# A change to a kernel

A Trainium2 kernel in raw Bass. Each change is traced through the code before it is run; then its result is given, and at the end why.

## The inputs

From the reference program:

~~~python
D_MODEL = 1024
BATCH = 1
SEQ = 256
DEPTH = 1
D_MIX = D_MODEL
HEAD_DIM = 64
MLSTM_HEADS = (D_MIX // 2) // HEAD_DIM
MOBA_HEADS = (D_MIX // 2) // HEAD_DIM
MLSTM_WIDTH = MLSTM_HEADS * HEAD_DIM
MOBA_WIDTH = MOBA_HEADS * HEAD_DIM
MLSTM_CHUNK = 128
CONV_WIDTH = 4
MOBA_BLOCK = 256
MOBA_TOPK = 3
MOBA_Q_CHUNK = 64
N_EXPERTS = 32
TOP_K = 4
D_FF = D_MODEL
SWIGLU_LIMIT = 7.0
SWIGLU_ALPHA = 1.702
PLE_DIM = 256
RMS_EPS = 1e-6
PROJ_COLS = 4 * MLSTM_WIDTH + 2 * MLSTM_HEADS + 3 * MOBA_WIDTH
kernel_name = "hymba_mlstm_moba_moe_block"
_drawn_inputs = setup_inputs
def setup_inputs(seed: int = 0) -> dict:
    key = jax.random.key(seed)
    ks = jax.random.split(key, 24)
    L = DEPTH
    def nrm(k, shape, scale):
        return jax.random.normal(k, shape, jnp.float32) * scale
    return {
        "x": nrm(ks[0], (BATCH, SEQ, D_MODEL), 1.0),
        "p": nrm(ks[1], (DEPTH, BATCH, SEQ, PLE_DIM), 1.0),
        "mix_norm_g": 1.0 + nrm(ks[2], (L, D_MODEL), 0.02),
        "w_in": nrm(ks[3], (L, D_MODEL, PROJ_COLS), D_MODEL ** -0.5),
        "conv_w": nrm(ks[4], (L, CONV_WIDTH, 2 * MLSTM_WIDTH), CONV_WIDTH ** -0.5),
        "conv_b": nrm(ks[5], (L, 2 * MLSTM_WIDTH), 0.02),
        "igate_b": nrm(ks[6], (L, MLSTM_HEADS), 0.1),
        "fgate_b": jnp.linspace(3.0, 6.0, MLSTM_HEADS, dtype=jnp.float32) + nrm(ks[7], (L, MLSTM_HEADS), 0.1),
        "mlstm_head_g": 1.0 + nrm(ks[8], (L, MLSTM_HEADS, HEAD_DIM), 0.02),
        "q_norm_g": 1.0 + nrm(ks[9], (L, HEAD_DIM), 0.02),
        "k_norm_g": 1.0 + nrm(ks[10], (L, HEAD_DIM), 0.02),
        "w_out": nrm(ks[11], (L, D_MIX, D_MODEL), D_MIX ** -0.5),
        "ffn_norm_g": 1.0 + nrm(ks[12], (L, D_MODEL), 0.02),
        "w_router": nrm(ks[13], (L, D_MODEL, N_EXPERTS), D_MODEL ** -0.5),
        "b_router": nrm(ks[14], (L, N_EXPERTS), 0.01),
        "w_gate_up": nrm(ks[15], (L, N_EXPERTS, D_MODEL, 2 * D_FF), D_MODEL ** -0.5),
        "b_gate_up": nrm(ks[16], (L, N_EXPERTS, 2 * D_FF), 0.02),
        "w_down": nrm(ks[17], (L, N_EXPERTS, D_FF, D_MODEL), D_FF ** -0.5),
        "b_down": nrm(ks[18], (L, N_EXPERTS, D_MODEL), 0.02),
        "ple_norm_g": 1.0 + nrm(ks[19], (L, D_MODEL), 0.02),
        "w_ple_gate": nrm(ks[20], (L, D_MODEL, D_MODEL), D_MODEL ** -0.5),
        "w_ple_proj": nrm(ks[21], (L, PLE_DIM, D_MODEL), PLE_DIM ** -0.5),
    }
def setup_inputs(seed=0):
    import zlib
    import numpy as np
    out = dict(_drawn_inputs(seed))
    spreads = {}
    factors = {'igate_b': 64.0,
     'q_norm_g': 4.822,
     'b_gate_up': 5.928,
     'b_down': 6.833,
     'ple_norm_g': 46.166}
    for name, (base, spread) in spreads.items():
        noise = np.random.default_rng([zlib.crc32(name.encode()), seed]).standard_normal(out[name].shape)
        drawn = base * np.exp(spread * noise) if base else spread * noise
        out[name] = __import__('jax').numpy.asarray(drawn.astype(out[name].dtype))
    for name, factor in factors.items():
        out[name] = (out[name] * factor).astype(out[name].dtype)
    return out
~~~

## The kernel

This version passes the check below. Parts that the changes do not touch are left out, as marked.

~~~python
from contextlib import ExitStack
import concourse.bass as bass
from concourse import mybir
F32 = mybir.dt.float32
I32 = mybir.dt.int32
U32 = mybir.dt.uint32
ALU = mybir.AluOpType
ACT = mybir.ActivationFunctionType
AX = mybir.AxisListType
P = 128
EPS = 1e-6
LIMIT = 7.0
# ... lines 13 to 18 left out
def hybrid_layer(nc, x, p, mix_norm_g, w_in, conv_w, conv_b, igate_b, fgate_b, mlstm_head_g, q_norm_g,
                 k_norm_g, w_out, ffn_norm_g, w_router, b_router, w_gate_up, b_gate_up, w_down, b_down,
                 ple_norm_g, w_ple_gate, w_ple_proj, out):
    S, D = x.shape[1:]
# ... lines 23 to 25 left out
    K = D // P
    TT = S // P
# ... lines 28 to 79 left out
    with ctx:
        def sb(name, shape, dt=F32):
            return ctx.enter_context(nc.sbuf_tensor(name, shape, dt))
        def sem(name):
            return ctx.enter_context(nc.semaphore(name))
        hu = ctx.enter_context(nc.psum_tensor("hu", [P, 4, NB], F32))
# ... lines 86 to 88 left out
        ident = sb("ident", [P, P])
# ... lines 90 to 105 left out
        early = arena[:, TT * D:]
        stat = sb("stat", [P, 64])
        keep = stat[:, 40:41]
# ... lines 109 to 140 left out
        gpart = num_xg[:, 0:S]
# ... lines 142 to 152 left out
        expo, dmat, smat = (early[:, i * 2 * TRI:(i + 1) * 2 * TRI].rearrange("p (a b) -> p a b", a=2) for i in range(3))
        decays = early[:, 0:2 * 2 * TRI].rearrange("p (a b) -> p a b", a=4)
        w_r = early[:, 6 * TRI + S:6 * TRI + 2 * S].rearrange("p (k e) -> p k e", k=K)
        before, ones = (early[:, 6 * TRI + 4 * S + i * P:6 * TRI + 4 * S + (i + 1) * P] for i in range(2))
        arow, mrow, negm, negmt, zrow = (early[0:H, 6 * TRI + i * S:6 * TRI + (i + 1) * S] for i in range(5))
        xg = num_xg[:, VX:VX + K * P].rearrange("p (k s) -> p k s", k=K)
        onehot = num_xg[:, NB:NB + S].rearrange("p (t e s) -> p t e s", t=TT, e=2)
        gatesT = num_xg[64:64 + E, NB + S:NB + 2 * S]
        ghot = early[:, 0:2 * S].rearrange("p (t e r s) -> p t e r s", t=TT, e=2, r=2)
        ghotT = early[:, 2 * S:4 * S].rearrange("p (e t) -> p e t", e=2)
        junk = early[:, 2816:2816 + NB]
        x2T = num_xg[:, 0:K * S].rearrange("p (t k s) -> p t k s", t=TT, k=K)
        lpart = early[:, 2048:2048 + S]
        eq = early[:, 2304:2304 + S].rearrange("p (t e k) -> p t e k", t=TT, e=E)
        xg0 = early[:, 2048:2048 + K * P].rearrange("p (k s) -> p k s", k=K)
        out_s = [num_xg[:, 0:NB], early[:, 4 * S:4 * S + NB]]
        pT = ple_s[:, TT - 1, D - NB:D].rearrange("p (k s) -> p k s", s=S)
        lin2 = ring[:, X3_SLOT, 0:TT * D].rearrange("p (t d) -> p t d", t=TT)
        y_junk = early[:, 2560:2560 + NB]
# ... lines 172 to 177 stand in the diff
        count_consts = sem("count_consts")
        x_loaded = [sem(f"x_loaded{t}") for t in range(TT)]
        wr_loaded = sem("wr_loaded")
        rows_loaded = sem("rows_loaded")
        mix_loaded = sem("mix_loaded")
# ... lines 183 to 189 stand in the diff
        wo_half = sem("wo_half")
        half_added = sem("half_added")
        total_ps = sem("total_ps")
        ring_full = [sem(f"ring_full{i}") for i in range(RING)]
        chunk_done = sem("chunk_done")
        job_ps = sem("job_ps")
        gpart_ps = sem("gpart_ps")
        gpart_ready = sem("gpart_ready")
        ss_ready = sem("ss_ready")
        sum_ready = sem("sum_ready")
        part_summed = sem("part_summed")
        root_warm = sem("root_warm")
        root_ready = sem("root_ready")
        rstd_ready = sem("rstd_ready")
        post_act = sem("post_act")
# ... lines 205 to 344 left out
        def done_job(j, ins):
            ins.then_inc(chunk_done if last_of_chunk(j) else job_ps, 1)
# ... lines 347 to 352 left out
            return pair + 1 + (pair >= NEXT_PAIR)
        def gathers(pair):
            return 2 + 2 * selections(pair - 1) if pair else 2
        QUAD_BANKS = [hu[:, 2, :], hu[:, 3, :], po[:, 0, :], po[:, 1, :]]
        def moe_slot(m):
            return arena[:, 0:4096] if SLOT_OF[m] == X_SLOT else ring[:, SLOT_OF[m], :]
        def gated(expert):
            return num_xg[:, VX:VX + NB] if expert == E - 1 else early[:, 3072:3072 + NB]
        X3_BANKS = [po[:, 1, :], hu[:, 0, :], hu[:, 2, :], hu[:, 3, :]]
        LAST_BANKS = [aux[:, 0, :], aux[:, 1, :], hu[:, 1, :], po[:, 0, :]]
        FIN = [(0, 0, NB), (1, 0, NB), (2, 0, NB), (3, 0, NB // 2), (3, NB // 2, NB)]
        def fin_bank(q, lo, hi):
            return (po[:, 1, :] if lo else LAST_BANKS[q])[:, lo:hi]
        def out_bank(q, lo):
            return po[:, 0, :] if lo else hu[:, q, :]
# ... lines 368 to 373 stand in the diff
        def _(sp):
            sp.dma_start(xt[:, 0, :], x_src[:, 0, :]).then_inc(x_loaded[0], 16)
            def load(n, dst, src):
                if n >= 6:
                    sp.wait_ge(chunk_done, n - 6 + 1)
                sp.dma_start(dst, src).then_inc(ring_full[PRE_SLOT[n]], 16)
            for k, loaded in ((0, first_loaded), (2, second_loaded), (4, third_loaded)):
                sp.dma_start(slot(0, NB, K)[:, k:k + 2, :], w_in_k[:, k:k + 2, SECTIONS[0]:SECTIONS[0] + NB]).then_inc(loaded, 16)
            sp.dma_start(xt[:, 1, :], x_src[:, 1, :]).then_inc(x_loaded[1], 16)
            load(0, slot(0, NB, K)[:, 6:K, :], w_in_k[:, 6:K, SECTIONS[0]:SECTIONS[0] + NB])
            sp.wait_ge(zero_ready, 2)
            sp.dma_start(w_if[:, :, 0:2 * H], w_in_k[:, :, IG:IG + 2 * H]).then_inc(small_loaded, 16)
            for n in range(1, len(SECTIONS)):
                load(n, slot(n, NB, K), w_in_k[:, :, SECTIONS[n]:SECTIONS[n] + NB])
                if n == 5:
                    sp.dma_start(pt_in[:], p_src).then_inc(late_loaded, 16)
                    sp.dma_start(g_head[:], mlstm_head_g[0].rearrange("h d -> (h d)")
                                 .rearrange("(o n) -> o n", o=1).to_broadcast([P, W])).then_inc(late_loaded, 16)
                    sp.dma_start(g_perm[:], ffn_norm_g[0].rearrange("(q k) -> q k", k=K)).then_inc(late_loaded, 16)
                    sp.dma_start(brb[:], b_router.to_broadcast([P, E])).then_inc(late_loaded, 16)
# ... lines 394 to 400 left out
            sp.dma_start(negbc.rearrange("p h s -> p (h s)"), negm_d.rearrange("h s -> (h s)").rearrange("(o n) -> o n", o=1)
                         .to_broadcast([P, H * S])).then_inc(negbc_loaded, 16)
# ... lines 403 to 504 left out
        def _(pool):
# ... lines 506 to 509 left out
            g.memset(ident[:], 0.0).then_inc(zero_ready, 1)
            g.memset(sel_part[:], 0.0).then_inc(zero_ready, 1)
            pool.wait_ge(zero_ready, 4)
            g.affine_select(out=ident[:], in_=ident[:], compare_op=ALU.not_equal, fill=1.0, base=0,
# ... lines 514 to 538 left out
            def mask_decay(h):
                pool.wait_ge(dmat_ready, h + 1)
                d = decays[:, h % 4, :].rearrange("p (b s) -> p b s", b=3)[:, 0:3:2, :]
                g.tensor_tensor(d, d, tri[:].rearrange("p (o s) -> p o s", o=1).to_broadcast([P, 2, P]),
                                ALU.mult).then_inc(dmask_ready, 1)
            def head_squares(grp):
                pool.wait_ge(post_step, POST * grp + 4)
                c = grp * S
                g.tensor_tensor(hm[:, :, W + c:W + c + S], hm[:, :, c:c + S], hm[:, :, c:c + S], ALU.mult)\
                 .then_inc(post_sq, 1)
            def output_gain(tt):
                pool.wait_ge(og_ready, tt + 1)
                g.tensor_tensor(og[:, tt, :], og[:, tt, :], g_head[:], ALU.mult).then_inc(ogg_ready, 1)
# ... lines 552 to 568 left out
            g.tensor_tensor(w_r[:], w_r[:], cols[:, :, 9:10].to_broadcast([P, K, E]), ALU.mult).then_inc(wr_ready, 1)
        @block.tensor
        def _(pe):
            mm = nc.tensor.matmul
# ... lines 573 to 584 left out
            def job(j):
                n = JOB_CHUNK[j]
                bank = hu[:, j % 2, :]
                if j >= 2:
                    evacuated(j - 2)
                if JOB_CHUNK[j - 1] != n:
                    wait_chunk(pe, n)
                if j < J_QK or j >= J_V:
                    tt = j % 2
                    for k in range(K):
                        last = mm(bank, hT[:, k, tt * P:(tt + 1) * P], slot(n, NB, K)[:, k, :],
                                  start=(k == 0), stop=(k == K - 1))
                else:
                    ct = (j - J_QK) % 4
                    for k in range(K):
                        last = mm(bank[:, 0:S], slot(n, NB, K)[:, k, ct * P:(ct + 1) * P], hT[:, k, :],
                                  start=(k == 0), stop=(k == K - 1))
                done_job(j, last)
            def w_out_part(q, ks, lo=0, hi=NB):
                tt, b = divmod(q, HALVES)
                bank = out_bank(q, lo)
                for k in ks:
                    n = CHUNK_WO_B if k >= 4 else CHUNK_WO_A
                    last = mm(bank[:, lo:hi], mixT[:, k, tt * P:(tt + 1) * P],
                              slot(n, D, 4)[:, k % 4, b * NB + lo:b * NB + hi], start=(k == 4), stop=(k == 3))
                return last
            def keep_warm(bank, count):
                for j in range(count):
                    tr(bank[:, j % 4 * P:(j % 4 + 1) * P], ident[:], ident[:])
            pe.wait_ge(zeros_ready, 1)
            for j in range(7):
                mm(hu[:, 1, j % 4 * P:(j % 4 + 1) * P], zeros, zeros, start=True, stop=True)
            pe.wait_ge(const_ready, 2)
            def raw_transposes(tt):
                pe.wait_ge(x_loaded[tt], 16)
                for k in range(K):
                    last = tr(QUAD_BANKS[2 * tt + k // 4][:, (k % 4) * P:(k % 4 + 1) * P], xt[:, tt, k:D:K], ident[:])
                    if k % 4 == 3:
                        last.then_inc(xT_ps, 1)
            def raw_job(tt, ks):
                for k in ks:
                    last = mm(hu[:, tt, :], rawT[:, k, tt * P:(tt + 1) * P], slot(0, NB, K)[:, k, :], start=(k == 0),
                              stop=(k == K - 1), skip_group_check=True)
                return last
            raw_transposes(0)
            for k in range(4):
                pe.wait_ge(hT_act, k + 1)
                if k == 0:
                    pe.wait_ge(first_loaded, 16)
                elif k == 2:
                    pe.wait_ge(second_loaded, 16)
                raw_job(0, [k])
            pe.wait_ge(hT_dve, 1)
            pe.wait_ge(third_loaded, 16)
            raw_job(0, range(4, 6))
# ... lines 640 to 649 stand in the diff
            for k in range(K):
                c = 32 * (k % 4)
                last = mm(aux[c:c + 32, 1, 0:S], w_if[:, k, :], rawT[:, k, :], start=(k < 4), stop=(k >= 4),
                          skip_group_check=True)
            last.then_inc(gpart_ps, 1)
            pe.wait_ge(rows_loaded, 16 * 8)
# ... lines 656 to 668 stand in the diff
                    pe.wait_ge(bqT_ready, i - 1)
                elif i == 0:
                    pe.wait_ge(gate_step, GATE_STEPS)
                for j in range(4):
                    last = tr(aux[:, i % 2, j * P:(j + 1) * P], normed[:, i % 2, j * P:(j + 1) * P], ident[:])
                last.then_inc(normT_ps, 1)
# ... lines 675 to 687 stand in the diff
            job(5)
            def head_rows(h):
                return slice(DH * (h % 2), DH * (h % 2) + DH)
            def moba_scores(i):
                if i == 0:
                    pe.wait_ge(bqT_ready, 4)
                else:
                    pe.wait_ge(bias_ready, 2 * i)
                for tt, (lo, hi) in enumerate(((0, P), (P, TRI))):
                    for h in (2 * i, 2 * i + 1):
                        r = head_rows(h)
                        q, k = bqT[r, h // 2, :], bqT[r, 4 + h // 2, :]
                        last = mm(po[:, h % 2, lo:hi], q[:, tt * P:(tt + 1) * P], k[:, 0:hi - lo], start=True, stop=True)
                last.then_inc(bscore_ps, 1)
            def moba_transposes(h):
# ... lines 703 to 708 left out
                for b in range(3):
                    last = tr((aux[:, 0, :] if h % 2 else hu[:, 2, :])[:, b * P:(b + 1) * P],
                              smat[:, h % 2, b * P:(b + 1) * P], ident[:])
                last.then_inc(pnT_ps, 1)
            def moba_values(i):
# ... lines 714 to 719 left out
                for tt, (lo, hi) in enumerate(((0, S), (S, TRI))):
                    for h in (2 * i, 2 * i + 1):
                        last = mm(bank[head_rows(h), tt * P:S], vb[:, tt, h * DH:(h + 1) * DH], dmat[:, h % 2, lo:hi],
# ... lines 723 to 725 left out
            for i in range(H // 2):
                job(J_QK + 2 * i)
                if i:
                    moba_values(i - 1)
                job(J_QK + 2 * i + 1)
# ... lines 731 to 734 left out
            def mlstm_scores(i):
# ... lines 736 to 741 left out
                for lo in (0, P):
                    for h in (2 * i, 2 * i + 1):
                        r = head_rows(h)
                        q, k = qkT[r, h // 2, :], qkT[r, 4 + h // 2, :]
                        last = mm(po[:, h % 2, 2 * lo:2 * lo + S - lo], k[:, lo:lo + P], q[:, lo:S], start=True, stop=True)
                last.then_inc(mscore_ps, 1)
            def mlstm_num(h):
# ... lines 749 to 757 left out
                mm(bank[:, 0:n], s[:, 0:P], vx[:, 0, h, :], start=True, stop=True)
                mm(bank[:, n:2 * n], s[:, P:S], vx[:, 0, h, :], start=True, stop=False)
                mm(bank[:, n:2 * n], s[:, S:TRI], vx[:, 1, h, :], start=False, stop=True).then_inc(num_ps, 1)
            def output_transposes(grp, bank):
                pe.wait_ge(hm_ready, grp + 1)
                for j in range(2):
                    for tt in range(TT):
                        c = grp * S + j * P
                        last = tr(bank[:, j * S + tt * P:j * S + (tt + 1) * P], hm[:, tt, c:c + P], ident[:])
                last.then_inc(hmT_ps, 1)
            job(J_V)
            moba_values(H // 2 - 1)
            job(J_V + 1)
            mlstm_scores(0)
            job(J_O)
# ... lines 773 to 775 left out
            job(J_O + 1)
# ... lines 777 to 803 left out
            def quad_transposes(q, bank, js=range(4)):
                for j in js:
                    last = tr(bank[:, j * P:(j + 1) * P], quad(xt, q)[:, j * P:(j + 1) * P], ident[:])
                last.then_inc(xq_ps, 1)
            def logit_parts(tt, ks=range(K)):
                for k in ks:
                    c = 32 * (k % 4)
                    last = mm(aux[c:c + E, tt, 0:P], w_r[:, k, :], x2T[:, tt, k, :], start=(k < 4),
                              stop=(k >= 4), skip_group_check=True)
                return last
            def logits(tt):
                pe.wait_ge(lpart_ready, tt + 1)
                mm(aux[:, tt, P:P + E], lpart[:, tt * P:(tt + 1) * P], sel_part[:], start=True, stop=True).then_inc(logit_ps, 1)
            def gather_part(tt, ks):
                for k in ks:
                    last = mm(hu[:, 2 + k // 4, (k % 4) * P:(k % 4 + 1) * P], h2[:, tt, k * P:(k + 1) * P],
# ... lines 820 to 822 left out
            def counts_here():
# ... lines 824 to 826 left out
                mm(po[:, 0, 0:E], before[:], mask[:, 0, :], start=True, stop=True).then_inc(pos_ps, 1)
            def totals(tt):
                return mm(po[:, 0, 2 * E:3 * E], ones[:], mask[:, tt, :], start=(tt == 0), stop=(tt == 1), skip_group_check=True)
# ... lines 830 to 856 left out
            mm(po[:, 1, 0:E], ones[:], mask[:, 0, :], start=True, stop=False, skip_group_check=True)
# ... lines 858 to 863 left out
            mm(po[:, 1, 0:E], before[:], mask[:, 1, :], start=False, stop=True, skip_group_check=True).then_inc(pos_ps, 1)
# ... lines 865 to 870 left out
            def gather_half(c, bank):
                for k in range(4 * c, 4 * c + 4):
                    for tt in range(TT):
                        last = mm(bank[:, (k % 4) * P:(k % 4 + 1) * P], h2[:, tt, k * P:(k + 1) * P],
                                  onehot[:, tt, :, :].rearrange("p e s -> p (e s)"), start=(tt == 0), stop=(tt == TT - 1))
                last.then_inc(xg_ps, 1)
            def scatter_expert(q, e, bank, more=False):
                tt, n = divmod(q, HALVES)
                r = slice(n * SLOTS, (n + 1) * SLOTS)
                return mm(bank, ghotT[r, e, tt * P:(tt + 1) * P], out_s[e][r, :], start=(e == 0), stop=(e == 1 and not more))
            def scatter(tt, biases):
# ... lines 882 to 884 left out
                if biases:
                    for n in range(HALVES):
                        last = mm(aux[:, n, :], gatesT[:, tt * P:(tt + 1) * P], bias[64:64 + E, n * NB:(n + 1) * NB],
                                  start=False, stop=True)
                last.then_inc(scatter_ps, 1)
            def embedding_transposes():
                pe.wait_ge(late_loaded, LATE)
                for k in range(PLE // P):
                    for tt in range(TT):
                        last = tr(aux[:, 1, k * S + tt * P:k * S + tt * P + P], pt_in[:, tt, k * P:(k + 1) * P], ident[:])
                last.then_inc(pT_ps, 1)
            def ple(q):
                tt, n = divmod(q, HALVES)
                for k in range(PLE // P):
                    last = mm(aux[:, n, :], pT[:, k, tt * P:(tt + 1) * P], w_pp[:, k, n * NB:(n + 1) * NB],
                              start=(k == 0), stop=(k == PLE // P - 1))
                last.then_inc(ple_ps, 1)
            def expert_rows(part, expert):
                return sel_part[32 * part:32 * part + E, expert:expert + 1].to_broadcast([E, SLOTS])
            def up_bias(e, expert, first):
                for b in range(2):
                    for n in range(HALVES):
                        mm(hu[n * SLOTS:(n + 1) * SLOTS, 2 * e + b, :], expert_rows(b, expert),
                           bias[32 * b:32 * b + E, n * NB:(n + 1) * NB], start=first, stop=False, skip_group_check=True)
            def up_block(e, rows_of, w, k, first, halves=range(2)):
                for b in halves:
                    for n in range(HALVES):
                        o = k % 2 * 2 * D + b * D + n * NB
                        last = mm(hu[n * SLOTS:(n + 1) * SLOTS, 2 * e + b, :], rows_of[:, k, e * SLOTS:(e + 1) * SLOTS],
                                  w[:, o:o + NB], start=first, stop=(k == K - 1), skip_group_check=True)
                return last
            def act_transposes(expert):
                for f in range(4):
                    last = tr(po[:, 1, f * P:(f + 1) * P], gated(expert)[:, f:NB:4], ident[:])
                last.then_inc(actT_ps, 1)
            def gate_rows():
                for tt in range(TT):
                    last = mm(aux[64:64 + E, 0, tt * P:(tt + 1) * P], gates[:, tt, :], ident[:], start=True, stop=True)
                last.then_inc(gatesT_ps, 1)
            def ghot_transposes():
                for e in range(2):
                    for tt in range(TT):
                        last = tr(po[:, 1, e * S + tt * P:e * S + (tt + 1) * P],
                                  ghot[:, tt, e, :, :].rearrange("p r s -> p (r s)"), ident[:])
                last.then_inc(ghotT_ps, 1)
            def down_rows(expert, h, w, bank, fs):
                for f in fs:
                    for n in range(HALVES):
                        o = f * D + n * NB
                        actT = gated(expert).rearrange("p (f s) -> p f s", s=P)
                        last = mm(bank[n * SLOTS:(n + 1) * SLOTS, :], actT[:, f, h * SLOTS:(h + 1) * SLOTS], w[:, o:o + NB],
# ... lines 936 to 1091 left out
            for q, lo, hi in FIN:
                tt, n = divmod(q, HALVES)
                for k in range(K):
# ... lines 1095 to 1100 left out
                    last = mm(fin_bank(q, lo, hi), x3T[:, k, tt * P:(tt + 1) * P],
# ... lines 1102 to 1107 left out
        def _(dve):
            v = nc.vector
            v.memset(zeros, 0.0).then_inc(zeros_ready, 1)
            def rstd(i):
                dve.wait_ge(root_ready, i + 1)
                v.reciprocal(stat[:, 16 + i:17 + i], stat[:, 8 + i:9 + i]).then_inc(rstd_ready, 1)
                dve.wait_ge(rstd_ready, i + 1)
                return stat[:, 16 + i:17 + i]
            v.memset(keep, 0.0).then_inc(keep_ready, 1)
            dve.wait_ge(mix_loaded, 16)
            for tt in range(TT):
                dve.wait_ge(xT_ps, 2 * tt + 2)
                v.tensor_tensor(rawT[:, 4:K, tt * P:(tt + 1) * P], QUAD_BANKS[2 * tt + 1].rearrange("p (k t) -> p k t", k=4),
                                g_mix[:, 4:K].rearrange("p (k o) -> p k o", o=1).to_broadcast([P, 4, P]), ALU.mult)\
                 .then_inc(hT_dve, 1)
                rstd(tt)
            def scaled(tt):
                r = slice(tt * P, (tt + 1) * P)
# ... lines 1126 to 1143 stand in the diff
                v.tensor_reduce(ss, sq_junk[:, i % 2 * W:(i % 2 + 1) * W].rearrange("p (h d) -> p h d", h=H), AX.X, ALU.add).then_inc(nstat, 1)
                dve.wait_ge(nroot, i + 1)
                v.reciprocal(small[:, 3 * H:4 * H], small[:, 2 * H:3 * H]).then_inc(nstat, 1)
                dve.wait_ge(nstat, 2 * i + 2)
                if i >= 2:
                    dve.wait_ge(normT_ps, i - 1)
                out = normed[:, i % 2, :].rearrange("p (h d) -> p h d", h=H)
                q = hu[:, i % 2, :].rearrange("p (h d) -> p h d", h=H)
                inv = small[:, 3 * H:4 * H].rearrange("p (h o) -> p h o", o=1).to_broadcast([P, H, DH])
                if i < TT:
                    v.scalar_tensor_tensor(out=out, in0=q, scalar=stat[:, 16 + i:17 + i], in1=inv, op0=ALU.mult, op1=ALU.mult)\
                     .then_inc(normed_ready, 1)
                else:
                    v.tensor_tensor(out, q, inv, ALU.mult).then_inc(normed_ready, 1)
            def normed_transposed(i):
                dve.wait_ge(normT_ps, i + 1)
                j, tt = 4 * (i // 2), i % 2
                v.tensor_scalar(bqT[:, j:j + 4, tt * P:(tt + 1) * P],
                                aux[:, i % 2, :].rearrange("p (j t) -> p j t", j=4),
# ... lines 1163 to 1168 stand in the diff
            def gate(ins):
                n[0] += 1
                ins.then_inc(gate_step, 1)
                dve.wait_ge(gate_step, n[0])
            gate(v.tensor_scalar(fpre, aux[0:H, 0, S:2 * S], fg_bias[:, 0:1], None, ALU.add))
            gate(v.tensor_scalar(fneg, fpre, -1.0, None, ALU.mult))
            gate(v.tensor_tensor(fneg, fneg, fpre, ALU.min))
            gate(v.tensor_scalar(fpre, fpre, 0.0, None, ALU.min))
            dve.wait_ge(gate_act, 2)
            gate(v.tensor_tensor(fpre, fpre, fln, ALU.subtract))
            gate(v.tensor_tensor_scan(blog, zrow[:], fpre, 0.0, ALU.add, ALU.add))
            gate(v.scalar_tensor_tensor(out=arow[:], in0=aux[0:H, 0, 0:S], scalar=ig_bias[:, 0:1], in1=blog,
                                        op0=ALU.add, op1=ALU.subtract))
            gate(v.tensor_tensor_scan(mrow[:], zrow[:], arow[:], 0.0, ALU.add, ALU.max))
            gate(v.tensor_scalar(negm[:], mrow[:], -1.0, None, ALU.mult))
# ... lines 1184 to 1190 stand in the diff
                    dve.wait_ge(gcol_ps, 1)
                    v.tensor_copy(acol[:].rearrange("p t h -> p (t h)"), hu[:, 2, 0:TT * H]).then_inc(acol_ready, 1)
            normed_transposed(3)
            def moba_max(h):
                dve.wait_ge(bscore_ps, h // 2 + 1)
                slope = 2.0 ** (-8.0 * (h + 1) / H)
                b = expo[:, h % 2, :]
                v.scalar_tensor_tensor(out=b, in0=dist[:], scalar=slope, in1=po[:, h % 2, 0:TRI],
                                       op0=ALU.mult, op1=ALU.add).then_inc(bias_ready, 1)
                dve.wait_ge(bias_ready, h + 1)
                v.tensor_reduce(negmax[:, h % 2, 0:1], b[:, 0:P], AX.X, ALU.max, negate=True).then_inc(bmax_ready, 1)
                v.tensor_reduce(negmax[:, h % 2, 1:2], b[:, P:TRI], AX.X, ALU.max, negate=True).then_inc(bmax_ready, 1)
            dve.wait_ge(const_ready, CONSTS)
            def normalised(h):
                dve.wait_ge(prob_ready, 2 * h + 2)
                inv = small[:, 48 + 2 * (h % 2):50 + 2 * (h % 2)]
                v.reciprocal(inv, psum_[:, h % 2, :]).then_inc(binv_ready, 1)
                dve.wait_ge(binv_ready, h + 1)
                for tt, (lo, hi) in enumerate(((0, P), (P, TRI))):
                    v.tensor_scalar(smat[:, h % 2, lo:hi], smat[:, h % 2, lo:hi], inv[:, tt:tt + 1], None,
                                    ALU.mult).then_inc(pn_ready, 1)
            def convolved(h):
                wait_job(dve, J_QK + h)
                src = hu[:, h % 2, 0:S]
                v.tensor_scalar(qkT[:, h, :], src, cols[:, h, 5:6], cols[:, h, 6:7], ALU.mult, ALU.add)\
                 .then_inc(conv_step, 1)
                for back in range(1, CONV):
                    dve.wait_ge(conv_step, CONV * h + back)
                    v.scalar_tensor_tensor(out=qkT[:, h, back:S], in0=src[:, 0:S - back],
                                           scalar=cols[:, h, 5 - back:6 - back], in1=qkT[:, h, back:S],
                                           op0=ALU.mult, op1=ALU.add).then_inc(conv_step, 1)
# ... lines 1222 to 1245 left out
            def mlstm_output(grp):
# ... lines 1247 to 1249 left out
                def wide(c):
                    return st(c).rearrange("p t (h o) -> p t h o", o=1).to_broadcast([P, TT, 4, DH])
# ... lines 1252 to 1257 left out
                step(v.scalar_tensor_tensor(out=st(0), in0=den, scalar=-1.0, in1=den, op0=ALU.mult, op1=ALU.max))
                step(v.tensor_tensor(st(0), st(0), emc[:, :, heads], ALU.max))
                step(v.reciprocal(st(1), st(0)))
                step(v.tensor_tensor(h4, num[:, :, heads, 0:DH], wide(1), ALU.mult))
# ... lines 1262 to 1265 left out
                step(v.tensor_tensor(h4, h4, wide(4), ALU.mult))
                dve.wait_ge(ogg_ready, TT)
                h3, g3 = (b[:, :, grp * S:(grp + 1) * S] for b in (hm, og))
                v.tensor_tensor(h3, h3, g3, ALU.mult).then_inc(hm_ready, 1)
# ... lines 1270 to 1275 left out
            def tile_sum(tt):
# ... lines 1277 to 1281 left out
                v.tensor_tensor(stat[:, 2 + tt:3 + tt], stat[:, first:first + 1], stat[:, c + 1:c + 2], ALU.add).then_inc(sum_ready, 1)
            def part_sum():
                dve.wait_ge(ss_ready, TT + 4)
                v.tensor_tensor(stat[:, 38:39], stat[:, 26:27], stat[:, 39:40], ALU.add).then_inc(part_summed, 1)
            def route_tile(tt):
                dve.wait_ge(logit_ps, tt + 1)
                routed(v.scalar_tensor_tensor(out=lg[:, tt, :], in0=aux[:, tt, P:P + E],
                                              scalar=stat[:, 16 + TT + tt:17 + TT + tt], in1=brb[:],
                                              op0=ALU.mult, op1=ALU.add))
                routed(v.max(top[:, tt, :], lg[:, tt, :]))
                routed(v.max_index(topi[:, tt, :], top[:, tt, :], lg[:, tt, :]))
                routed(v.tensor_tensor(eq[:, tt, :, :],
                                       iota_e[:].rearrange("p (e o) -> p e o", o=1).to_broadcast([P, E, TOP_K]),
                                       topi[:, tt, 0:TOP_K].rearrange("p (o k) -> p o k", o=1).to_broadcast([P, E, TOP_K]),
                                       ALU.is_equal))
                v.tensor_reduce(mask[:, tt, :], eq[:, tt, :, :], AX.X, ALU.add).then_inc(mask_ready, 1)
                v.tensor_scalar(stat[:, 32 + tt:33 + tt], top[:, tt, 0:1], -1.0, None, ALU.mult).then_inc(negtop_ready, 1)
            def positions(tt):
                dve.wait_ge(pos_ps, tt + 1)
                dve.wait_ge(mask_ready, tt + 1)
                routed(v.scalar_tensor_tensor(out=posm[:, tt, 0:E], in0=po[:, tt, 0:E],
                                              scalar=1.0, in1=mask[:, tt, :], op0=ALU.add, op1=ALU.mult))
            def selection(tt):
                v.tensor_tensor(onehot[:, tt, :, :], iota_s[:].rearrange("p (b s) -> p b s", b=1).to_broadcast([P, 2, SLOTS]),
                                posm[:, tt, 0:2].rearrange("p (e o) -> p e o", o=1).to_broadcast([P, 2, SLOTS]),
# ... lines 1307 to 1316 left out
            def weighted_scores(h):
# ... lines 1318 to 1321 left out
                v.scalar_tensor_tensor(out=smat[:, h % 2, :], in0=po[:, h % 2, 0:TRI], scalar=DH ** -0.5,
                                       in1=decays[:, h % 4, :], op0=ALU.mult, op1=ALU.mult).then_inc(smat_ready, 1)
# ... lines 1324 to 1351 left out
            def one_hot(first):
                v.tensor_tensor(onehot, iota_s[:].rearrange("p (a b s) -> p a b s", a=1, b=1).to_broadcast([P, TT, 2, SLOTS]),
                                posm[:, :, first].rearrange("p t (e o) -> p t e o", o=1).to_broadcast([P, TT, 2, SLOTS]),
# ... lines 1355 to 1363 left out
            def gathered(count, banks, rows_of):
                for c in range(2):
                    dve.wait_ge(xg_ps, count + (c + 1))
                    v.tensor_tensor(rows_of[:, 4 * c:4 * c + 4, :], banks[:, c, :].rearrange("p (k s) -> p k s", k=4),
                                    g_perm[:, 4 * c:4 * c + 4].rearrange("p (k o) -> p k o", o=1).to_broadcast([P, 4, P]),
                                    ALU.mult).then_inc(xg_ready, 1)
            gathered(0, hu[:, 2:4, :], xg0)
            dve.wait_ge(route_exp, TT)
            routed(v.tensor_tensor(gates[:], gates[:], mask[:], ALU.mult))
            routed(v.tensor_reduce(stat[:, 34:36], gates[:], AX.X, ALU.add))
            routed(v.reciprocal(stat[:, 36:38], stat[:, 34:36]))
            for tt in range(TT):
                v.tensor_scalar(gates[:, tt, :], gates[:, tt, :], stat[:, 36 + tt:37 + tt], None, ALU.mult)\
# ... lines 1377 to 1384 left out
            with dve.Fori(0, npass) as ps:
                for pair in range(PAIRS):
                    pairs = ps * PAIRS
                    experts = ps * (2 * PAIRS)
                    def gated_selection():
                        for tt in range(TT):
                            for e in range(2):
                                n = 2 * pair + e
                                last = v.tensor_scalar(ghot[:, tt, e, :, :],
                                                       iota_s[:].rearrange("p (r s) -> p r s", r=1).to_broadcast([P, 2, SLOTS]),
                                                       posm[:, tt, n:n + 1], gates[:, tt, n:n + 1], ALU.is_equal, ALU.mult)
                        last.then_inc(ghot_ready, 1)
                    def activation(e):
# ... lines 1398 to 1406 left out
                        v.tensor_tensor(glu, glu, hu[:, 2 * e, :], ALU.mult).then_inc(gated_ready, 1)
                        dve.wait_ge(lin_ready, experts + (n + 1))
                        dve.wait_ge(gated_ready, experts + (n + 1))
                        v.scalar_tensor_tensor(out=glu, in0=lin, scalar=1.0, in1=glu,
                                               op0=ALU.add, op1=ALU.mult).then_inc(act_ready, 1)
# ... lines 1412 to 1421 left out
                    if pair == 1:
                        dve.wait_ge(keep_ready, ps * 2 + 1)
                        for tt in range(TT):
                            dve.wait_ge(x_loaded[tt], ps * 16 + 16)
                            dve.wait_ge(scatter_ps, ps * (TT * ROUNDS) + (tt + 1))
                            for n in range(HALVES):
                                q = tt * HALVES + n
                                v.scalar_tensor_tensor(out=quad(xt, q), in0=quad(xt, q), scalar=keep, in1=aux[:, n, :],
                                                       op0=ALU.mult, op1=ALU.add).then_inc(base_done, 1)
                            for n in range(HALVES):
# ... lines 1432 to 1435 left out
                                v.scalar_tensor_tensor(out=xq, in0=x2, scalar=stat[:, 8 + TT + tt:9 + TT + tt], in1=xq,
                                                       op0=ALU.mult, op1=ALU.add).then_inc(y_done, 1)
# ... lines 1438 to 1459 left out
                v.memset(stat[:, 8 + TT:8 + 2 * TT], 0.0).then_inc(keep_ready, 1)
# ... lines 1461 to 1465 left out
            def quad_columns(q):
                dve.wait_ge(xq_ps, QUADS + q + 2)
                for j in range(4):
                    k = 4 * (q % HALVES) + j
                    v.tensor_scalar(x3T[:, k, q // HALVES * P:(q // HALVES + 1) * P], X3_BANKS[q][:, j * P:(j + 1) * P],
                                    cols[:, k, 1:2], None, ALU.mult).then_inc(hT_dve, 1)
            for tt in range(TT):
                quad_columns(2 * tt + 1)
            for tt in range(TT):
                dve.wait_ge(ss_ready, 3 * TT + HALVES * (tt + 1) + 1)
                c = 28 + 2 * tt
                v.tensor_tensor(stat[:, 4 + tt:5 + tt], stat[:, c:c + 1], stat[:, c + 1:c + 2], ALU.add).then_inc(sum_ready, 1)
                rstd(2 * TT + tt)
            for i, (q, lo, hi) in enumerate(FIN):
# ... lines 1480 to 1482 left out
                v.tensor_tensor(quad(xs, q)[:, lo:hi], quad(lin2, q)[:, lo:hi], quad(ple_s, q)[:, lo:hi], ALU.mult)\
# ... lines 1484 to 1487 left out
        def _(act):
            a = nc.scalar
            def root(i, src, wait):
                if wait:
                    act.wait_ge(sum_ready, i - 1)
                a.activation(stat[:, 8 + i:9 + i], src, ACT.Sqrt, scale=1.0 / D, bias=eps_t[:]).then_inc(root_ready, 1)
# ... lines 1494 to 1504 left out
                    act.dma_start(rows[r:r + 1, c * DH:(c + 1) * DH], g).then_inc(rows_loaded, 16)
            act.dma_start(rows[9:10, :], ffn_norm_g).then_inc(rows_loaded, 16)
            def raw_half(tt):
                act.wait_ge(xT_ps, 2 * tt + 1)
                for k in range(4):
                    a.activation(rawT[:, k, tt * P:(tt + 1) * P], QUAD_BANKS[2 * tt][:, k * P:(k + 1) * P], ACT.Copy,
                                 scale=g_mix[:, k:k + 1]).then_inc(hT_act, 1)
            def row_root(tt):
                act.wait_ge(x_loaded[tt], 16)
                if tt:
                    act.wait_ge(ss_ready, tt)
                a.activation(sq_junk[:], xt[:, tt, :], ACT.Square, accum_out=stat[:, tt:tt + 1]).then_inc(ss_ready, 1)
                act.wait_ge(ss_ready, tt + 1)
                root(tt, stat[:, tt:tt + 1], False)
            act.wait_ge(mix_loaded, 16)
# ... lines 1520 to 1526 stand in the diff
                if i >= 2:
                    act.wait_ge(nstat, 2 * (i - 2) + 1)
                sq = sq_junk[:, i % 2 * W:(i % 2 + 1) * W]
                if i < TT:
                    act.wait_ge(rstd_ready, i + 1)
                    a.activation(sq, hu[:, i % 2, :], ACT.Square, scale=stat[:, 16 + i:17 + i]).then_inc(sq_ready, 1)
                else:
# ... lines 1534 to 1540 stand in the diff
                    a.activation(fln, fln, ACT.Ln, bias=1.0).then_inc(gate_act, 1)
            act.wait_ge(gcol_ps, 1)
            act.dma_start(negm_d, negm).then_inc(negm_stored, 16)
            a.activation(emc[:].rearrange("p t h -> p (t h)"), hu[:, 3, 0:TT * H], ACT.Exp).then_inc(emc_ready, 1)
            for tt in range(TT):
                wait_job(act, J_VB + tt)
                a.copy(vb[:, tt, :], hu[:, tt, :]).then_inc(vb_ready, 1)
            def moba_exp(h):
                act.wait_ge(bmax_ready, 2 * h + 2)
                if h >= 2:
                    act.wait_ge(pnT_ps, h - 1)
                for tt, (lo, hi) in enumerate(((0, P), (P, TRI))):
                    a.activation(smat[:, h % 2, lo:hi], expo[:, h % 2, lo:hi], ACT.Exp, bias=negmax[:, h % 2, tt:tt + 1],
                                 accum_out=psum_[:, h % 2, tt:tt + 1]).then_inc(prob_ready, 1)
            def moba_pair(i):
                act.wait_ge(bo_ps, i + 1)
# ... lines 1557 to 1616 left out
            def quad_squares(q, col, buf):
                act.wait_ge(ss_ready, TT + col - 24 + (col >= 28))
                a.activation(buf, quad(xt, q), ACT.Square, accum_out=stat[:, col:col + 1]).then_inc(ss_ready, 1)
# ... lines 1620 to 1627 left out
            def tile_h2(tt):
                act.wait_ge(rstd_ready, TT + tt + 1)
                a.activation(h2[:, tt, :].rearrange("p (k q) -> p k q", k=K), xt[:, tt, :].rearrange("p (q k) -> p k q", k=K),
                             ACT.Copy, scale=stat[:, 16 + TT + tt:17 + TT + tt]).then_inc(xs_ready, 1)
# ... lines 1632 to 1634 left out
            def last_squares(col, lo, hi, count):
                act.wait_ge(ss_ready, count)
                a.activation(junk[:, 0:hi - lo], quad(xt, QUADS - 1)[:, lo:hi], ACT.Square, accum_out=stat[:, col:col + 1])\
# ... lines 1638 to 1644 left out
            root(TT, stat[:, 2:3], True)
# ... lines 1646 to 1658 left out
            root(TT + 1, stat[:, 3:4], True)
            logit_rows(1)
            tile_h2(1)
            for tt in range(TT):
                act.wait_ge(negtop_ready, tt + 1)
                a.activation(gates[:, tt, :], lg[:, tt, :], ACT.Exp, bias=stat[:, 32 + tt:33 + tt]).then_inc(route_exp, 1)
# ... lines 1665 to 1727 left out
            for tt in range(TT):
                root(2 * TT + tt, stat[:, 4 + tt:5 + tt], True)
            for i, (q, lo, hi) in enumerate(FIN):
                tt = q // HALVES
                act.wait_ge(rstd_ready, 2 * TT + tt + 1)
                act.wait_ge(fin_ps, i + 1)
                a.activation(quad(lin2, q)[:, lo:hi], fin_bank(q, lo, hi), ACT.Sigmoid,
                             scale=stat[:, 16 + 2 * TT + tt:17 + 2 * TT + tt]).then_inc(fin_sig, 1)
# ... lines 1736 to 1738 left out
def kernel(**inputs):
# ... lines 1740 to 1744 left out
    for name in _INS:
        a = np.ascontiguousarray(inputs[name])
        arrays[f"in_{name}"] = a
        args.append(nc.dram_tensor(f"in_{name}", a.shape, mybir.dt.from_np(a.dtype), kind="ExternalInput").ap())
    args.append(nc.dram_tensor("out_x", inputs["x"].shape, F32, kind="ExternalOutput").ap())
# ... lines 1750 to 1752 left out
~~~

## The check

Each version is built for the chip and then run in the instruction-level simulator with its race detector on. The run must end, and the outputs must be finite and agree with the reference within bounds. A version can fail by a data race, a semaphore race, a deadlock, NaN or inf, wrong values, a read of memory that it has not written, or a refusal by the build. The simulator fills memory that was never written with NaN and refuses most reads of bytes that still belong to an earlier tile.

## Change 1, to the kernel above

~~~diff
--- before.py
+++ after.py
@@ -172,6 +172,7 @@
         x3T = ring[:, X3_SLOT, TT * D:TT * D + K * S].rearrange("p (k s) -> p k s", k=K)
         zeros = early[:, 0:P]
         sq_junk = early[:, 2 * S:2 * S + D]
+        scales = early[:, 6 * S:7 * S]
         const_ready = sem("const_ready")
         zero_ready = sem("zero_ready")
         zeros_ready = sem("zeros_ready")
@@ -183,7 +184,8 @@
         first_loaded = sem("first_loaded")
         second_loaded = sem("second_loaded")
         third_loaded = sem("third_loaded")
-        rowb_ps = sem("rowb_ps")
+        scales_stored = sem("scales_stored")
+        scales_loaded = sem("scales_loaded")
         small_loaded = sem("small_loaded")
         late_loaded = sem("late_loaded")
         wo_ps = sem("wo_ps")
@@ -368,6 +370,7 @@
         def quad(buf, q):
             return buf[:, q // HALVES, (q % HALVES) * NB:(q % HALVES + 1) * NB]
         xt_d = nc.dram_tensor("xt_scratch", (P, TT, D), F32).ap()
+        scale_d = nc.dram_tensor("scale_scratch", (TT, P), F32).ap()
         negm_d = nc.dram_tensor("negm_scratch", (H, S), F32).ap()
         block = ctx.enter_context(nc.Block())
         @block.sync
@@ -640,10 +643,6 @@
             raw_transposes(1)
             wait_chunk(pe, 0)
             done_job(0, raw_job(0, range(6, K)))
-            for tt in range(TT):
-                pe.wait_ge(rstd_ready, tt + 1)
-                last = mm(hu[:, 3, tt * P:(tt + 1) * P], stat[:, 16 + tt:17 + tt].to_broadcast([P, P]), ident[:], start=True, stop=True)
-            last.then_inc(rowb_ps, 1)
             pe.wait_ge(hT_act, 8)
             pe.wait_ge(hT_dve, 2)
             pe.wait_ge(small_loaded, 16 * 3)
@@ -656,13 +655,12 @@
             for k in range(K):
                 last = tr(hu[:, 2, k * ROWS:(k + 1) * ROWS], rows[:, k * P:(k + 1) * P], ident[0:ROWS, 0:ROWS])
             last.then_inc(cols_ps, 1)
-            raw_job(1, range(0, 2))
+            done_job(1, raw_job(1, range(K)))
             pe.wait_ge(gpart_ready, 2)
             pe.wait_ge(const_ready, 6)
             for gi in range(2):
                 last = mm(aux[0:H, 0, gi * S:(gi + 1) * S], sel_part[:, gi * H:(gi + 1) * H], gpart, start=True, stop=True)
             last.then_inc(gate_ps, 1)
-            done_job(1, raw_job(1, range(2, K)))
             def norm_transposes(i):
                 pe.wait_ge(normed_ready, i + 1)
                 if i >= 2:
@@ -675,13 +673,13 @@
             pe.wait_ge(xs_ready, TT)
             job(2)
             norm_transposes(0)
+            job(3)
+            norm_transposes(1)
             pe.wait_ge(cols_ready, 1)
             for c, src in enumerate((arow, negmt)):
                 for tt in range(TT):
                     last = tr(hu[:, 2 + c, tt * H:(tt + 1) * H], src[:, tt * P:(tt + 1) * P], ident[0:H, 0:H])
             last.then_inc(gcol_ps, 1)
-            job(3)
-            norm_transposes(1)
             job(4)
             norm_transposes(2)
             norm_transposes(3)
@@ -1126,18 +1124,18 @@
                 dve.wait_ge(hT_act, 4 * tt + 4)
                 dve.wait_ge(hT_dve, tt + 1)
                 v.tensor_tensor(hT[:, :, r], rawT[:, :, r],
-                                hu[:, 3, r].rearrange("p (o t) -> p o t", o=1).to_broadcast([P, K, P]), ALU.mult)\
+                                scales[:, r].rearrange("p (o t) -> p o t", o=1).to_broadcast([P, K, P]), ALU.mult)\
                  .then_inc(xs_ready, 1)
-            dve.wait_ge(rowb_ps, 1)
-            scaled(0)
             dve.wait_ge(gpart_ps, 1)
             v.tensor_copy(gpart, aux[:, 1, 0:S]).then_inc(gpart_ready, 1)
-            dve.wait_ge(gpart_ready, 1)
-            v.tensor_tensor(gpart, gpart, hu[:, 3, 0:S], ALU.mult).then_inc(gpart_ready, 1)
             dve.wait_ge(cols_ps, 1)
             v.tensor_copy(cols[:].rearrange("p k r -> p (k r)"), hu[:, 2, 0:K * ROWS]).then_inc(cols_ready, 1)
-            scaled(1)
             dve.wait_ge(cols_ready, 1)
+            dve.wait_ge(scales_loaded, 16)
+            dve.wait_ge(gpart_ready, 1)
+            v.tensor_tensor(gpart, gpart, scales, ALU.mult).then_inc(gpart_ready, 1)
+            for tt in range(TT):
+                scaled(tt)
             def normed_half(i):
                 ss = small[:, 0:H]
                 dve.wait_ge(sq_ready, i + 1)
@@ -1163,6 +1161,8 @@
                                 cols[:, 0, 7 + i // 2:8 + i // 2], DH ** -0.5 if i < 2 else 1.0,
                                 ALU.mult, ALU.mult).then_inc(bqT_ready, 1)
             normed_half(0)
+            normed_half(1)
+            normed_transposed(0)
             dve.wait_ge(gate_ps, 1)
             dve.wait_ge(const_ready, 7)
             n = [0]
@@ -1184,7 +1184,7 @@
             gate(v.scalar_tensor_tensor(out=negmt[:], in0=mrow[:], scalar=-1.0, in1=blog,
                                         op0=ALU.mult, op1=ALU.subtract))
             assert n[0] == GATE_STEPS
-            for i in range(1, 4):
+            for i in range(2, 4):
                 normed_half(i)
                 normed_transposed(i - 1)
                 if i == 1:
@@ -1520,7 +1520,13 @@
             raw_half(0)
             row_root(0)
             row_root(1)
+            act.wait_ge(rstd_ready, TT)
+            for tt in range(TT):
+                act.dma_start(scale_d[tt:tt + 1, :].rearrange("o p -> p o"), stat[:, 16 + tt:17 + tt]).then_inc(scales_stored, 16)
             raw_half(1)
+            act.wait_ge(scales_stored, 16 * TT)
+            act.dma_start(scales, scale_d.rearrange("t p -> (t p)").rearrange("(o n) -> o n", o=1).to_broadcast([P, S]))\
+               .then_inc(scales_loaded, 16)
             act.wait_ge(root_warm, 1)
             for i in range(4):
                 wait_job(act, J_NORM + i)
@@ -1534,7 +1540,7 @@
                     a.activation(sq, hu[:, i % 2, :], ACT.Square).then_inc(sq_ready, 1)
                 act.wait_ge(nstat, 2 * i + 1)
                 a.activation(small[:, 2 * H:3 * H], small[:, 0:H], ACT.Sqrt, scale=1.0 / DH, bias=eps_t[:]).then_inc(nroot, 1)
-                if i == 0:
+                if i == 1:
                     act.wait_ge(gate_step, 3)
                     a.activation(fln, fneg, ACT.Exp).then_inc(gate_act, 1)
                     act.wait_ge(gate_act, 1)
~~~

### Trace

1. Hunks in diff order.
- `scales = early[:, 6 * S:7 * S]` is a new view, columns 1536 to 1791 of `early` for S = 256.
- `rowb_ps` goes, and `scales_stored` and `scales_loaded` come.
- `scale_d`, a DRAM scratch of (2, 128), is added.
- PE loses the two broadcast matmuls into `hu[:, 3]`.
- PE runs `raw_job(1, range(K))` in one piece before the gate matmuls into `aux[0:H, 0, ...]`.
- PE moves `job(3)` and `norm_transposes(1)` ahead of the gate-column transposes into `hu[:, 2]` and `hu[:, 3]`.
- DVE takes scales from SBUF, in a new order: gpart copy, cols copy, gpart multiply, `scaled(0)`, `scaled(1)`.
- DVE adds `normed_half(1)` and `normed_transposed(0)` before the gate chain.
- The DVE loop becomes `range(2, 4)`.
- ACT gets two stores, a wait and a broadcast load.
- The ACT gate Exp and Ln move from trip 0 to trip 1.

2. Does `scales` overlap live bytes? `sq_junk` is `early[:, 2 * S:2 * S + D]`, columns 512 to 1535, so it stops just below 1536. `zeros` is 0 to 127. The five rows `arow` to `zrow` start at 6 * TRI, and with TRI = 384 (smat's slices are P and TRI - P = 2P) that is 2304. `smat` covers 1536 to 2303, but its first printed writer is `moba_exp`, which waits on `bmax_ready` far behind the readers of `scales`. Among printed names there is no early overlap; names in left-out lines are not judged.

3. Are the DRAM round trip's orders closed? ACT waits `rstd_ready` >= 2 before both stores, so the reciprocals are complete. Each store adds 16 to `scales_stored`, and ACT waits for 32, the full total of both, before the load. The Trainium skill's DMA page says only the full increment proves that data has landed; both DMAs are included in 32. The load adds 16 to `scales_loaded`, and DVE waits for 16 before its first read. The shapes are [128, 1] into [128, 1], and 256 values broadcast to [128, 256]. Closed.

4. Can ACT's new `rstd_ready` wait stall forever, standing before `raw_half(1)`? `rstd(1)` on DVE needs `xT_ps` >= 4 and `root_ready` >= 2. The roots come from `row_root(0)` and `row_root(1)`, earlier on ACT. `xT_ps` reaches 4 after `raw_transposes(1)`, for which PE needs `hT_act` 1 to 4, `hT_dve` 1, loads and `x_loaded[1]`; none needs `raw_half(1)`. `rstd_ready` becomes 2, ACT proceeds, `hT_act` reaches 8, and PE's `pe.wait_ge(hT_act, 8)` passes.

5. The reordered gpart chain: the copy raises `gpart_ready` to 1, DVE waits for 1, and the multiply raises it to 2. PE waits for 2 before the gate matmuls. Before that PE has issued cols transposes and job 1, neither depending on the multiply. `gate_ps` gets its increment. Both `scaled` calls then give `xs_ready` 2. Nothing stalls here.

6. First normalisation trips. ACT trip 0: job 0 is done, `rstd_ready` >= 1 holds, `sq_ready` = 1. DVE `normed_half(0)`: reduce, `nstat` = 1; ACT sqrt, `nroot` = 1; reciprocal, `nstat` = 2; multiply, `normed_ready` = 1. ACT trip 1 gives `sq_ready` = 2. DVE `normed_half(1)`: `nstat` = 3, ACT sqrt `nroot` = 2, `nstat` = 4, `normed_ready` = 2. For i = 1 there is no `normT_ps` wait. ACT then waits `gate_step` >= 3.

7. Next on DVE is the added `normed_transposed(0)`, whose first line is `dve.wait_ge(normT_ps, i + 1)`, thus `normT_ps` >= 1. Who raises it, and under what wait? Only `last.then_inc(normT_ps, 1)` at the end of `norm_transposes`. PE reaches `norm_transposes(0)` after `xs_ready` 2 and `job(2)`. It waits `normed_ready` >= 1, which holds. Then for i = 0 it takes `elif i == 0:` and `pe.wait_ge(gate_step, GATE_STEPS)`.

8. What is `GATE_STEPS`, and where are its increments? `gate(...)` is called ten times, and `assert n[0] == GATE_STEPS` fixes it at 10. Every printed `gate_step` increment is inside `gate`, on DVE, in the chain that the change now places after `normed_transposed(0)`. The first of them, the `fpre` add, cannot issue while DVE sits at the `normT_ps` wait. So PE waits for `gate_step` 10, DVE for `normT_ps` 1, and ACT for `gate_step` 3. Before the change the chain ran between `normed_half(0)` and `normed_transposed(0)`, so PE's wait was met. Now the cycle is closed on every schedule.

9. Could `job(2)` let anything through first, or stop PE sooner? Its `evacuated(0)` body is left out. Whichever way it behaves, PE does not get beyond `norm_transposes(0)`, and `normT_ps` stays 0. PE's wait also protects `aux[:, 0, :]`, where the gate logits are still unread, so its count is not incidental.

10. Remaining places. The loop is now `for i in range(2, 4):`, yet the body keeps `if i == 1:` around the `gcol_ps` wait and the copy to `acol`. Trips are 2 and 3, so the copy never issues, and `acol_ready` gets no increment from it. Its consumers are in left-out lines; a waiter would hang, and an unwaited reader would find `acol` unwritten. This lies later than step 8.

11. Moving the `hu[:, 2]` and `hu[:, 3]` gate columns behind `norm_transposes(1)` keeps `pe.wait_ge(cols_ready, 1)` before the bank 2 overwrite. Bank 3 was last read by DVE's raw product for tile 0, covered by PE's `hT_dve` waits. There is no printed race ahead of the stall. On ACT, `act.wait_ge(gate_step, 3)` in trip 1 simply joins the same stall.

12. Weighing: the scale round trip appears ordered. The certain fault met first is the DVE and PE cycle between `normT_ps` >= 1 and `gate_step` >= 10. The lost `acol` copy is a second, later fault. The forecast is a deadlock in which the simulator stops with PE, DVE and ACT waiting.

Verdict before the run: it deadlocks (chance of passing: 2 in 100).

### Result

The version deadlocked.

~~~text
DeadlockException: Deadlock detected!
simulate(): machine quiescent with 53 timeline(s) still parked — deadlock:
  core 0 I-1378: parked on SemWait { wait: SyncWait { sync_type: semaphore, id: 161, ant_name: Some("gate_step"), wait_mode: sem_ge_imm, wait_value: Some(10), wait_reg: None }, receive_overhead_ns: 35 }
  core 0 I-1501: parked on SemWait { wait: SyncWait { sync_type: semaphore, id: 161, ant_name: Some("gate_step"), wait_mode: sem_ge_imm, wait_value: Some(10), wait_reg: None }, receive_overhead_ns: 29 }
[cut]
~~~

## Trying a fix

Steps 7 and 8 found this: I-1378 and I-1501, of 53 parked timelines, wait for `gate_step` (id 161) >= 10; the message is cut after them. The repair must run the gate chain before `normed_transposed(0)`, and supply the `acol` copy that step 10 found missing.

~~~diff
--- before.py
+++ after.py
@@ -1163,5 +1163,4 @@
             normed_half(0)
             normed_half(1)
-            normed_transposed(0)
             dve.wait_ge(gate_ps, 1)
             dve.wait_ge(const_ready, 7)
@@ -1185,8 +1184,9 @@
                                         op0=ALU.mult, op1=ALU.subtract))
             assert n[0] == GATE_STEPS
+            normed_transposed(0)
             for i in range(2, 4):
                 normed_half(i)
                 normed_transposed(i - 1)
-                if i == 1:
+                if i == 2:
                     dve.wait_ge(gcol_ps, 1)
                     v.tensor_copy(acol[:].rearrange("p t h -> p (t h)"), hu[:, 2, 0:TT * H]).then_inc(acol_ready, 1)
~~~

DVE now reaches `gate_step` 10 without `normT_ps`; ACT's trip 1 has its `nstat` 3 before it waits for `gate_step` 3. PE then passes `norm_transposes(0)`. The `acol` copy in trip 2 follows `normed_transposed(1)`, and PE raises `gcol_ps` right after `norm_transposes(1)`, before anything that needs trip 3. What remains is an overlap of `scales` or `sq_junk` with a view in left-out lines, or a left-out wait that assumed the old order. Chance of passing: 85 in 100.

The patched version passed the check.

The pass confirms that the chain, run before `normed_transposed(0)`, ends the stall and that the `acol` copy in trip 2 meets the check; it was not run on a chip, and neither hunk was tested alone. It is a cure. It gives up the early place of `normed_transposed(0)` ahead of the gate chain; `normed_half(1)` stays ahead. No other printed place needs mending.

## Why change 1 failed

The deciding rule is in the code: a wait must not stand before the increments on which its own producer depends. Before the change, `normed_half(0)` was followed directly by the gate chain, and `normed_transposed(0)` came only in the loop's first trip, with the `acol` copy behind it. The Trainium skill's hang page names unsatisfiable semaphore waits as a cause of hangs, so a chip would hang too (not run there).

The trace in hindsight. The forecast of a deadlock was right; steps 7 and 8 decided it and hold. Step 1 miscounts slightly: ACT gets two new waits, on `rstd_ready` and on `scales_stored`, not one; steps 3 and 4 treat both. Step 9 left the unprinted `evacuated` body open and did not depend on it. Step 10's lost `acol` copy is real in the printed code, though its consumers are left out. The failing run stopped before it, and the patched version mends it in the same patch, so no run shows what its loss alone would do. The patched version keeps the scale round trip, which supports step 3 in the simulator.

To carry over. When work is hoisted ahead of a chain on one engine, follow each hoisted wait to its producer on the other engine and check that no wait before that producer's increment needs the chain now behind. Where a loop's start moves, check every `if i == ...` in its body.
